# A change to a kernel

A Trainium2 kernel in raw Bass. Each change is traced through the code before it is run; then its result is given, and at the end why.

## The inputs

From the reference program:

~~~python
D_MODEL = 1024
BATCH = 1
SEQ = 512
DEPTH = 1
PLE_DIM = 256
MLA_HEADS = 4
QK_NOPE_DIM = 128
QK_ROPE_DIM = 64
QK_HEAD_DIM = QK_NOPE_DIM + QK_ROPE_DIM
V_HEAD_DIM = 128
Q_LORA_RANK = 256
KV_LORA_RANK = 128
ROPE_THETA = 10000.0
MLA_WIDTH = MLA_HEADS * V_HEAD_DIM
Q_BLOCK = 128
MLSTM_HEADS = 4
MLSTM_HEAD_DIM = 128
MLSTM_WIDTH = MLSTM_HEADS * MLSTM_HEAD_DIM
CONV_WIDTH = 4
CHUNK = 64
D_MIX = MLA_WIDTH + MLSTM_WIDTH
IN_SIZES = (Q_LORA_RANK, KV_LORA_RANK, QK_ROPE_DIM, MLSTM_WIDTH, MLSTM_WIDTH, MLSTM_WIDTH, MLSTM_WIDTH, MLSTM_HEADS, MLSTM_HEADS)
D_IN = sum(IN_SIZES)
D_FF = ((8 * D_MODEL + 3 * 256 - 1) // (3 * 256)) * 256
EPS = 1e-6
DIFF_HEADS = 4
DIFF_HEAD_DIM = 64
DIFF_WIDTH = DIFF_HEADS * 2 * DIFF_HEAD_DIM
FOX_HEADS = 8
FOX_HEAD_DIM = 64
FOX_WIDTH = FOX_HEADS * FOX_HEAD_DIM
MIX_WIDTH = DIFF_WIDTH + FOX_WIDTH
IN_COLS = 3 * DIFF_WIDTH + 3 * FOX_WIDTH + FOX_HEADS
D_FF_2 = 4 * D_MODEL
N_BUCKETS = 32
MAX_DISTANCE = 128
NEG = -1e30
def setup_inputs(seed=0):
    out = dict(first_inputs(seed))
    for name, value in second_inputs(seed + 1).items():
        if name != "x":
            out[name + "_2"] = value
    return out
def setup_inputs(seed=0):
    import zlib
    import numpy as np
    out = dict(_drawn_inputs(seed))
    spreads = {}
    factors = {'q_norm': 4.841,
     'kv_norm': 2.756,
     'conv_b': 14.835,
     'gate_bias_i': 200.0,
     'b_f_2': 48.032,
     'lam_q1_2': 200.0,
     'lam_k1_2': 4.229,
     'lam_q2_2': 120.336,
     'lam_k2_2': 21.592,
     'subln_g_2': 2.743,
     'mlstm_norm': 5.226}
    for name, (base, spread) in spreads.items():
        noise = np.random.default_rng([zlib.crc32(name.encode()), seed]).standard_normal(out[name].shape)
        drawn = base * np.exp(spread * noise) if base else spread * noise
        out[name] = __import__('jax').numpy.asarray(drawn.astype(out[name].dtype))
    for name, factor in factors.items():
        out[name] = (out[name] * factor).astype(out[name].dtype)
    return out
~~~

## The kernel

This version passes the check below. Parts that the changes do not touch are left out, as marked.

~~~python
import math
from contextlib import ExitStack
import numpy as np
import concourse.bass as bass
from concourse import mybir
F32 = mybir.dt.float32
F32R = mybir.dt.float32r
I32 = mybir.dt.int32
ALU = mybir.AluOpType
ACT = mybir.ActivationFunctionType
AXIS_X = mybir.AxisListType.X
P = 128
S = 512
ST = S // P
# ... lines 15 to 30 left out
DF_H, DF_D, FX_H, FX_D = 4, 64, 8, 64
# ... lines 32 to 77 left out
NORM_NO, SQ0, ADD0, RSTD0 = {}, {}, {}, {}
# ... lines 79 to 103 left out
HEADS = {"ml": ML_H, "mla": MLA_H, "df": DF_H, "fx": FX_H}
PER_UNIT = {"ml": (2, 1), "mla": (1, 1), "df": (2, 2), "fx": (1, 1)}
# ... lines 106 to 109 left out
FILLS = {"ml": {step: (key, 0, KD) for step, key in ((0, "mo2"), (1, "mo3"), (17, "cq0"), (18, "cq1"), (19, "ckv"), (20, "kpe"))},
         "mla": {0: ("qn1", 0, 2), 2: ("qn2", 0, 2), 4: ("qn3", 0, 2)},
         "df": (halves("dk1", 0, 1) | halves("dq2", 2, 3) | halves("dk2", 4, 5) | halves("dq3", 6, 7) | halves("dk3", 8, 9)
                | halves("fq0", 10, 11) | halves("fk0", 12, 13) | halves("gates2", 14, 15) | halves("fq1", 16, 17) | halves("fk1", 18, 19)),
         "fx": (halves("fq2", 1, 2) | halves("fk2", 4, 5) | halves("fq3", 7, 8) | halves("fk3", 10, 11)
                | eighth(0, 13) | eighth(1, 16) | eighth(2, 18) | eighth(3, 21) | eighth(4, 24) | eighth(5, 27) | eighth(6, 30) | eighth(7, 33))}
def fill_begun(a, step):
    f = FILLS[a].get(step)
    return f[0] if f and f[1] == 0 else None
def fill_ended(a, step):
    f = FILLS[a].get(step)
# ... lines 121 to 123 left out
SCORE0, EXP0, UNIT0, HEAD0 = {}, {}, {}, {}
_s = _e = _u = _h = 0
for _name in ATTN:
    SCORE0[_name], EXP0[_name], UNIT0[_name], HEAD0[_name] = _s, _e, _u, _h
    _s += HEADS[_name] * ST * PER_UNIT[_name][0]
    _e += HEADS[_name] * ST * PER_UNIT[_name][1]
    _u += HEADS[_name] * ST
    _h += HEADS[_name]
# ... lines 132 to 137 stand in the diff
PAIR_START, PAIR_COLS = (0, 3 * P), 11 * P
MIX_HI, MIX_LO, SET = 0, 8, 16
QH, QL, KH, KL, VH, VL, ROWS, SEL, BIAS = (SET + n for n in (0, 4, 8, 12, 16, 20, 24, 26, 12))
A_QPE, A_KH, A_KL, A_KPE_H, A_KPE_L, A_VH, A_VL = (SET + n for n in (8, 12, 16, 20, 21, 22, 26))
ARENA = SET + 30
# ... lines 143 to 157 left out
    return (df_tiles(h) if key[0] == "d" else FX_TILES[h])["low"]
PROB, MO, TMP, SSUM, SQ, RSTD, NTILES = 0, 4, 8, 10, 11, 13, 14
RANK_SQ = (PROB + 3, SQ + 1, MO + 2)
POS, TURNS = MO, MO + 1
# ... lines 162 to 168 stand in the diff
    h = (step - lag) // ST
    return h if step >= lag and (step - lag) % ST == 0 and h < HEADS[a] - (a == "ml") else None
def first_turn(it):
    return isinstance(it, int) and it == 0
def plan_psum(sem):
    uses, freed = {}, {}
    def use(key, bank, full, free, turns=1, step=0):
        uses[key] = (bank, freed.get(bank), full)
        freed[bank] = (free[0], free[1] + (turns - 1) * step)
# ... lines 178 to 185 left out
    def fill(key):
# ... lines 187 to 194 left out
            use(key, STAT_BANK, filled, split(key))
        elif key[:2] == "mo":
            use(key, STAT_BANK, slab(key), (sem.gate_in, int(key[2]) + 1))
        else:
# ... lines 199 to 204 stand in the diff
                stat(f"{a}{h}", sem.head_normed, tail + h)
            if fill_begun(a, step) and (a, step) not in DRAIN:
                fill(fill_begun(a, step))
        for u in range(HEADS[a] * ST):
            for j in range(per):
                n = SCORE0[a] + per * u + j
                if a == "ml" and j == 1:
                    free = (sem.gated, u + 1)
                else:
                    free = (sem.exp_done, EXP0[a] + PER_UNIT[a][1] * u + j + 1)
                use(("score", a, u, j), SCORE_BANKS[a][(per * u + j) % len(SCORE_BANKS[a])], (sem.score_ready, n + 1), free)
            n = UNIT0[a] + u
# ... lines 217 to 223 stand in the diff
        use(f"mv{t}", t, slab("mv", 3), split(f"mv{t}"))
    stat("attn_pre", sem.rstd_copied, 1)
    use("gates1", 4, slab("gates1"), (sem.gate_rows, 2))
# ... lines 227 to 232 left out
    attention("ml", 1)
# ... lines 234 to 246 left out
    attention("mla")
# ... lines 248 to 278 left out
    use(("stat", "df"), STAT_BANK, (sem.stat_ready, n + 1), (sem.root_done, n + 1))
    for t in range(ST):
        use(f"fv{t}", t + 3, slab("fv", 3), split(f"fv{t}"))
    for h in range(DF_H):
        filled = (sem.spread_ready, n + 1) if h == DF_H - 1 else (sem.df_spread, h + 1)
        use(("spread", f"df{h}"), DF_SPREAD_BANKS[h], filled, (sem.head_normed, ML_H + h + 1))
# ... lines 285 to 308 left out
    use(("last", 0), 4, (sem.part_done, 3), (sem.half_added, KD))
    use(("last", 1), 5, (sem.slab_used, NSLABS), (sem.half_added, KD + 1))
# ... lines 311 to 313 left out
class Semaphores:
    def __init__(self, new):
# ... lines 316 to 325 left out
        self.sq_done = new("sq_done")
# ... lines 327 to 355 left out
        self.exp_done = new("exp_done")
        self.gated = new("gated")
        self.probs_ready = new("probs_ready")
# ... lines 359 to 362 left out
        self.ctx_scaled = new("ctx_scaled")
        self.head_normed = new("head_normed")
        self.mix_hi = new("mix_hi")
        self.mix_lo = new("mix_lo")
# ... lines 367 to 410 left out
        self.part_done = new("part_done")
        self.group_done = new("group_done")
        self.df_spread = new("df_spread")
        self.df_stat = new("df_stat")
# ... lines 415 to 420 stand in the diff
        def sb(name, shape, dt):
            return ctx.enter_context(nc.sbuf_tensor(name, shape, dt))
        h_sb = sb("residual", [P, KD, S], F32)
        u_at = nc.sbuf_base
        u_hi, u_lo = sb("u_hi", [P, KD, S], F32R), sb("u_lo", [P, KD, S], F32R)
        arena_at = nc.sbuf_base
        arena = sb("arena", [P, ARENA, S], F32R)
        part = nc.alloc_sbuf_tensor_at("part", [P, KD, S], F32, offset=u_at + -u_at % 32)
        kept = nc.alloc_sbuf_tensor_at("kept", [P, DF_H, S], F32, offset=arena_at + -arena_at % 32 + (MIX_HI + 4) * S * 4)
        tiles_at = nc.sbuf_base
        tiles = sb("tiles", [P, NTILES, S], F32)
# ... lines 432 to 439 left out
        rowsum = sb("rowsum", [P, NEXP], F32)
        rowinv = negmax
# ... lines 442 to 447 left out
        bank = [ctx.enter_context(nc.psum_tensor(f"bank{n}", [P, S], F32)) for n in range(8)]
        ident = square[:, 0]
# ... lines 450 to 456 left out
        sem = Semaphores(lambda name: ctx.enter_context(nc.semaphore(name)))
        uses = plan_psum(sem)
        slab_loaded = [ctx.enter_context(nc.semaphore(f"slab_loaded{n}")) for n in range(2)]
        key_twice = [ctx.enter_context(nc.semaphore(f"key_twice{h}")) for h in range(DF_H)]
        fox_query_set = [ctx.enter_context(nc.semaphore(f"fox_query_set{p}")) for p in range(FX_H // 2)]
        fox_key_set = [ctx.enter_context(nc.semaphore(f"fox_key_set{p}")) for p in range(FX_H // 2)]
        fox_rows_set = [ctx.enter_context(nc.semaphore(f"fox_rows_set{h}")) for h in range(FX_H)]
        x_loaded = [ctx.enter_context(nc.semaphore(f"x_loaded{k}")) for k in range(KD)]
        def full(eng, key, it=0, step=0):
            b, _, (filled, value) = uses[key]
            eng.wait_ge(filled, at(value, it, step))
            return bank[b]
# ... lines 469 to 502 left out
        def fx_rows(h):
            return slice((h % 2) * FX_D, (h % 2 + 1) * FX_D), 4 + h // 2
        block = ctx.enter_context(nc.Block())
        @block.sync
        def _(sp):
# ... lines 508 to 521 left out
            def twice(h):
                sp.wait_ge(sem.operand_lo, SPLIT_NO[f"dk{h}"] + 1)
                for j in range(2):
                    own, other = head_rows(j), head_rows(1 - j)
                    for tile in (df_tiles(h)["k"][j], df_tiles(h)["low"][j]):
                        sp.dma_start(arena[other, tile].bitcast(F32), arena[own, tile].bitcast(F32)).then_inc(key_twice[h], 16)
            def fox_query(p):
                sp.wait_ge(sem.operand_hi, SPLIT_NO[f"fq{p}"] + 1)
                for j in range(2):
                    own = head_rows(j)
                    sp.dma_start(arena[own, FX_TILES[p]["one"][j]].bitcast(F32), arena[own, FX_TILES[p]["q"][j]].bitcast(F32)).then_inc(fox_query_set[p], 16)
            def fox_key(p):
                sp.wait_ge(sem.operand_hi, SPLIT_NO[f"fk{p}"] + 1)
                for j in range(2):
                    own, other = head_rows(j), head_rows(1 - j)
                    sp.dma_start(arena[other, FX_TILES[p]["k"][j]].bitcast(F32), arena[own, FX_TILES[p]["k"][j]].bitcast(F32)).then_inc(fox_key_set[p], 16)
            def fox_rows():
                sp.wait_ge(sem.operand_lo, SPLIT_NO["ncum"] + 1)
                for h in range(FX_H):
                    other = head_rows(1 - h % 2)
                    sp.dma_start(arena[other, FX_TILES[h // 2]["low"][h % 2]].bitcast(F32), forget_rows[other, :].bitcast(F32)).then_inc(fox_rows_set[h], 16)
# ... lines 543 to 571 left out
        def _(pool):
# ... lines 573 to 576 left out
            def sum_of_squares(name):
                for k in range(1, KD):
                    pool.wait_ge(sem.sq_done, SQ0[name] + k + 1)
# ... lines 580 to 591 left out
            for k in range(1, KD):
                pool.wait_ge(sem.sq_done, SQ0["pre_2"] + k + 1)
# ... lines 594 to 615 left out
        def _(pe):
            def claim(key):
                b, before, _ = uses[key]
                if before:
                    pe.wait_ge(*before)
                return bank[b]
# ... lines 622 to 681 left out
            def stat(name):
                o = claim(("stat", name))
                if name == "cq":
                    pe.wait_ge(sem.sq_done, SQ0[name] + 2)
# ... lines 686 to 693 left out
                if "post" in name or not ADDS[name]:
                    pe.wait_ge(sem.sq_done, SQ0[name] + SQUARES[name])
# ... lines 696 to 701 left out
            def spread(name):
# ... lines 703 to 705 left out
                for i in token_tiles(name):
                    last = pe.matmul(o[:, i * P:(i + 1) * P], rstds[:, RSTD0[name], i:i + 1].to_broadcast([P, P]), ident, start=True, stop=True)
                last.then_inc(sem.spread_ready, 1)
            def projection(key, first=0, end=KD):
                if first == 0:
                    claim(key)
# ... lines 712 to 716 left out
            def fx_fill(key, first, end):
# ... lines 718 to 721 left out
                if m == 0:
                    pe.wait_ge(sem.mix_lo, HEAD0["df"] + DF_H)
                o, slot = claim(key), arrived("out2a", m // 2)
                for k in range(KD // 2):
                    last = three(o[:, :], slab(0, slot, m % 2 * (KD // 2) + k), pair(MIX_HI + k, MIX_LO + k), k == 0, k == KD // 2 - 1)
                last.then_inc(sem.slab_used if m % 2 else sem.part_ready, 1)
            def attention(a, score, values, tail, fill=projection):
                units = HEADS[a] * ST
                for step in range(units + LAG_TAIL[a]):
                    v = step - LAG_T
# ... lines 732 to 738 stand in the diff
                        last.then_inc(sem.pT_ready, 1)
                    if step < units:
                        score(step, step // ST, step % ST)
                    v = step - LAG_PV
                    if 0 <= v < units and v % 2:
                        h, i = v // ST, v % ST
                        b, before, _ = uses[("ctx", a, h)]
                        if i == 1 and before:
                            pe.wait_ge(*before)
                        pe.wait_ge(sem.pT_lo, UNIT0[a] + v + 1)
# ... lines 749 to 767 left out
                        last.then_inc(sem.ctx_ready, 1)
                    if tail and at_head(a, step, LAG_HEAD + 1) is not None:
                        stat(f"{a}{at_head(a, step, LAG_HEAD + 1)}")
                    if tail and at_head(a, step, LAG_HEAD + 3) is not None:
# ... lines 772 to 777 stand in the diff
            tokens("mv", "mv", fresh=0, norm="attn_pre")
            features("gates1", arrived("gates1"), 0, [u(k) for k in range(KD)]).then_inc(sem.slab_used, 1)
            pe.wait_ge(sem.square_loaded, 16)
            spread("attn_pre")
# ... lines 782 to 786 left out
            o = claim("gate_cols")
# ... lines 788 to 794 left out
            pe.matmul(claim("bias")[0:DF_H, :], rel_bias, onehot, start=True, stop=True).then_inc(sem.bias_ready, 1)
            def ml_score(n, h, i):
                w = (i + 1) * P
                o = claim(("score", "ml", n, 0))
# ... lines 799 to 822 left out
            for i in range(ST):
                x = [part[:, 2, i * P:(i + 1) * P] for part in (u_hi, u_lo)]
                three(claim(f"v{i}")[:, :], x, slab(0, slot, 4, S), True, True).then_inc(sem.values_ready, 1)
# ... lines 826 to 857 left out
            pe.wait_ge(sem.mix_lo, 8)
# ... lines 859 to 951 left out
            attention("df", df_score, lambda h, j: pair(VH + j, VL + j, cols_=slice(h * P, (h + 1) * P)), False)
            def df_stats():
                o = claim(("stat", "df"))
                for h in range(DF_H):
                    pe.wait_ge(sem.sq_done, SQ0["df"] + h + 1)
# ... lines 957 to 959 left out
            def df_spreads():
                pe.wait_ge(sem.rstd_done, NORM_NO["df"] + 1)
                for h in range(DF_H):
                    o = claim(("spread", f"df{h}"))
                    for i in range(ST):
                        factor = rstds[:, RSTD0["df"] + h, i:i + 1].to_broadcast([P, P])
                        last = pe.matmul(o[:, i * P:(i + 1) * P], factor, ident, start=True, stop=True)
                    last.then_inc(sem.spread_ready if h == DF_H - 1 else sem.df_spread, 1)
            for n in range(KD // 2):
                slot = arrived("fv", n)
                for k in (2 * n, 2 * n + 1):
                    for i in range(ST):
                        o = claim(f"fv{i}") if k == 0 else bank[uses[f"fv{i}"][0]]
                        x = [part_[:, k, i * P:(i + 1) * P] for part_ in (u_hi, u_lo)]
                        last = three(o[:, :], x, slab(0, slot, (k % 2) * ST, S), k == 0, k == KD - 1)
                last.then_inc(sem.slab_used, 1)
                if n == 0:
# ... lines 977 to 982 stand in the diff
                p, j = h // 2, h % 2
                if i == 0:
                    pe.wait_ge(sem.operand_lo, SPLIT_NO[f"fk{p}"] + 1)
# ... lines 986 to 989 left out
                for queries, keys in (("q", "k"), ("one", "low")):
                    pe.matmul(o[:, 0:w], arena[:, FX_TILES[p][queries][j], i * P:w], arena[:, FX_TILES[p][keys][j], 0:w],
                              start=queries == "q", stop=False)
                pe.matmul(o[:, i * P:w], ident_r, mask_r, start=False, stop=True).then_inc(sem.score_ready, 1)
            attention("fx", fx_score, lambda h, j: pair(VH + j, VL + j, cols_=slice(h // 2 * P, (h // 2 + 1) * P)), False, fx_fill)
            pe.wait_ge(sem.mix_lo, 20)
            def ob(m, c, part_, between=None):
                s = OUT2B[m // 2]
                pe.wait_ge(sem.slab_lo, s + 1)
                o = claim(("ob", m, c))
                for k in range(KD // 2):
                    last = three(o[:, part_], slab(0, out_slot(OUT2B, m // 2), m % 2 * (KD // 2) + k), pair(MIX_HI + 4 + k, MIX_LO + 4 + k, cols_=part_), k == 0, k == KD // 2 - 1)
# ... lines 1002 to 1020 left out
            for half in range(2):
# ... lines 1022 to 1042 left out
                def down(it, tiles_=range(2), half=half):
                    for i in tiles_:
                        o = None
                        for n in range(2):
                            slot = arrived(f"down_{half}", 2 * i + n, it, 4)
                            if n == 0:
                                key = ("down", half, i)
                                free = sem.half_copied if half == 0 else sem.half_added
                                o = claim(key) if first_turn(it) else bank[uses[key][0]]
                                if not first_turn(it):
                                    pe.wait_ge(free, at(i + 1 - 2, it, 2))
# ... lines 1054 to 1078 left out
        def _(act):
            def slab_hi(s, it=0, step=0):
# ... lines 1081 to 1086 left out
                nc.scalar.activation(w_hi[:, s % 2], raw[:, s % 2], ACT.Copy).then_inc(sem.slab_hi, 1)
            def out_hi(slabs, m):
# ... lines 1089 to 1091 left out
                nc.scalar.activation(w_hi[:, out_slot(slabs, m)], raw[:, s % 2], ACT.Copy).then_inc(sem.slab_hi, 1)
            def aside_hi(s):
                act.wait_ge(slab_loaded[s % 2], (s // 2 + 1) * 16)
                nc.scalar.activation(aside(s, 0), raw[:, s % 2], ACT.Copy).then_inc(sem.slab_hi, 1)
            def operand_hi(name, dst, src, scale=1.0):
                nc.scalar.activation(dst, src, ACT.Copy, scale=scale).then_inc(sem.operand_hi, 1)
# ... lines 1098 to 1107 left out
            def square_into(name, k, src):
# ... lines 1109 to 1117 left out
                nc.scalar.activation(dst, src, ACT.Square).then_inc(sem.sq_done, 1)
            def pre_hi(r, ready, s, norm=None, gain=None, also=None):
                hi = arena if r == 2 else u_hi
                for k in range(KD):
# ... lines 1122 to 1124 left out
                    nc.scalar.activation(hi[:, k], h_sb[:, k], ACT.Copy, scale=col(gain, k) if gain else 1.0).then_inc(sem.u_hi, 1)
# ... lines 1126 to 1131 left out
            def pre_hi_by_parts(r, name, norm, gain, between):
                for c, part_ in enumerate(PARTS):
                    for k in range(KD):
                        act.wait_ge(sem.h_done, H0[name] + c * KD + k + 1)
                        nc.scalar.activation(u_hi[:, k, part_], h_sb[:, k, part_], ACT.Copy, scale=col(gain, k)).then_inc(sem.u_hi, 1)
                        between(c, k)
                        if c:
                            nc.scalar.activation(t(k), h_sb[:, k], ACT.Square).then_inc(sem.sq_done, 1)
            def rows_of_factors(name):
                nc.scalar.activation(t(RSTD), full(act, ("spread", name))[:, :], ACT.Copy).then_inc(sem.rstd_copied, 1)
# ... lines 1142 to 1146 left out
            def attention(a, softmax, head, filled=None):
                units = HEADS[a] * ST
                per = PER_UNIT[a][1]
                slots = 4
                for step in range(units + LAG_TAIL[a]):
                    v = step - LAG_EXP
                    if 0 <= v < units:
                        if a != "ml" and v >= slots:
                            act.wait_ge(sem.pT_ready, UNIT0[a] + v - slots + 1)
                        for j in range(per):
                            softmax(v, v // ST, v % ST, j)
                    v = step - LAG_T
                    if 0 <= v < units:
                        n = UNIT0[a] + v
                        w = (v % ST + 1) * P
                        o = full(act, ("pT", a, v))
                        if n >= 4:
                            act.wait_ge(sem.ctx_ready, n // 2 - 1)
                        nc.scalar.activation(transposed(0, v % ST), by_key_tile(o, w), ACT.Copy).then_inc(sem.pT_hi, 1)
                    if fill_ended(a, step - 1):
                        filled(fill_ended(a, step - 1))
                    key = fill_begun(a, step)
                    if key and key[:2] == "oa":
                        if int(key[2]) % 2 == 0:
                            slab_hi(SLAB0["out2a"] + int(key[2]) // 2)
                    elif key and a != "mla":
                        slab_hi(SLAB0[key])
                    head(step)
            def softmax_exp(a):
                def run(n, h, i, j):
                    e = EXP0[a] + PER_UNIT[a][1] * n + j
                    w = (i + 1) * P
                    act.wait_ge(sem.negmax_done, e - ML_H * ST + 1)
                    o = bank[uses[("score", a, n, j)][0]]
                    nc.scalar.activation(tiles[:, PROB + exp_slot(a, n, j), 0:w], o[:, 0:w], ACT.Exp, bias=negmax[:, e:e + 1],
                                         accum_out=rowsum[:, e:e + 1]).then_inc(sem.exp_done, 1)
                return run
# ... lines 1184 to 1234 left out
                        act.wait_ge(sem.pT_ready, UNIT0["ml"] + ML_H * ST)
# ... lines 1236 to 1245 left out
                nc.scalar.activation(tiles[:, PROB + exp_slot("ml", n, 0), 0:w], o[:, 0:w], ACT.Exp,
                                     bias=neg_m[:, i * ML_H + h:i * ML_H + h + 1]).then_inc(sem.exp_done, 1)
# ... lines 1248 to 1257 left out
                        act.wait_ge(sem.head_normed, (0 if a == "ml" else ML_H) + h + 1)
# ... lines 1259 to 1263 left out
                    act.wait_ge(sem.mix_lo, HEAD0["ml"] + h - 1)
# ... lines 1265 to 1295 left out
            def plain_head(a, rows):
                def run(step):
                    if a == "mla" and step == 2:
                        act.wait_ge(sem.head_normed, ML_H)
                        nc.scalar.activation(ar(MIX_HI + 4 + ML_H - 1), t(TMP + 1), ACT.Copy).then_inc(sem.mix_hi, 1)
                    h = at_head(a, step, LAG_HEAD)
                    if h is not None:
                        r, tile = rows(h)
                        nc.scalar.activation(arena[r, MIX_HI + tile], full(act, ("ctx", a, h))[r, :], ACT.Copy).then_inc(sem.mix_hi, 1)
                return run
            attention("mla", softmax_exp("mla"), plain_head("mla", lambda h: (slice(0, P), h)), mla_filled)
            def copy_and_square(name, norm, slabs, it):
                for i in range(2):
# ... lines 1309 to 1314 left out
                    nc.scalar.activation(t(SQ + i), o[:, :], ACT.Square).then_inc(sem.sq_done, 1)
                    nc.scalar.activation(tiles[:, m], o[:, :], ACT.Copy).then_inc(sem.out_copied, 1)
            nc.scalar.activation(root_table[:, :], col("one"), ACT.Sqrt)
            def out1(m, c, part_):
# ... lines 1319 to 1321 left out
                nc.scalar.activation(tiles[:, SQ + m % 2, part_], o[:, part_], ACT.Square).then_inc(sem.sq_done, 1)
                nc.scalar.activation(tiles[:, m, part_], o[:, part_], ACT.Copy).then_inc(sem.out_copied, 1)
# ... lines 1324 to 1344 left out
            def glu(it):
                for i in range(4):
# ... lines 1347 to 1354 left out
                    else:
                        act.wait_ge(sem.hidden_scaled, at(m + 1, it, 2))
                        nc.scalar.activation(arena[:, at(m, it, 2)], t(SQ + m), ACT.Copy).then_inc(sem.hidden_hi, 1)
# ... lines 1358 to 1372 left out
            def keep_projection(k):
                if k == 1:
                    slab_hi(SLAB0["proj"] + 1)
                for n in range(k + 1 if k else 0, min(k + 2, KD)):
                    act.wait_ge(sem.y_scaled, Y0["ffn_post"] + n + 1)
                    nc.scalar.activation(t(n), full(act, f"proj{n}")[:, :], ACT.Copy).then_inc(sem.proj_done, 1)
            pre_hi(2, lambda k: act.wait_ge(sem.h_done, H0["ffn_post"] + k + 1), SLAB0["ple"], also=keep_projection)
            def next_hi(k):
                act.wait_ge(sem.h_done, H0["ple"] + k + 1)
                nc.scalar.activation(u_hi[:, k], h_sb[:, k], ACT.Copy, scale=col("ln_attn_pre_2", k)).then_inc(sem.u_hi, 1)
                nc.scalar.activation(t(k), h_sb[:, k], ACT.Square).then_inc(sem.sq_done, 1)
# ... lines 1384 to 1421 left out
            e_row, l_row = tiles[0:FX_H, PROB + 1], tiles[0:FX_H, PROB + 2]
            nc.scalar.activation(e_row, e_row, ACT.Exp, scale=-1.0).then_inc(sem.act_step, 1)
            act.wait_ge(sem.act_step, 2)
            nc.scalar.activation(l_row, e_row, ACT.Ln, bias=cols[0:FX_H, COLS["one"]:COLS["one"] + 1]).then_inc(sem.forget_log, 1)
            for h in range(DF_H):
                act.wait_ge(sem.ctx_scaled, h + 1)
                if h >= 2:
                    act.wait_ge(sem.df_stat, h - 1)
                nc.scalar.activation(t(SQ + h % 2), kept[:, h], ACT.Square).then_inc(sem.sq_done, 1)
            slab_hi(SLAB0["fv"] + 1)
            n = NORM_NO["df"]
            o = full(act, ("stat", "df"))
            all_roots = roots[:, RSTD0["df"]:RSTD0["df"] + DF_H].rearrange("p h n -> p (h n)")
            nc.scalar.activation(all_roots, o[:, 0:DF_H * ST], ACT.Sqrt, scale=1.0 / P, bias=col("eps_down")).then_inc(sem.root_done, 1)
            act.wait_ge(sem.forget_cum, 1)
            nc.scalar.activation(forget_rows[0:FX_H, :], tiles[0:FX_H, PROB + 3], ACT.Copy)
            operand_hi("ncum", forget_rows[HALF:HALF + FX_H, :], tiles[0:FX_H, PROB + 3])
            slab_hi(SLAB0["fv"] + 2)
            for h in range(DF_H):
                act.wait_ge(sem.head_normed, ML_H + h + 1)
                nc.scalar.activation(ar(MIX_HI + h), t(TMP + h % 2), ACT.Copy).then_inc(sem.mix_hi, 1)
            slab_hi(SLAB0["fv"] + 3)
            tokens_hi("fv", VH, "pre_2")
            def fx_filled(key):
                if key[:2] != "oa":
                    projected_hi(key)
# ... lines 1448 to 1454 stand in the diff
                if m >= 2:
                    act.wait_ge(sem.ssum_done, ADD0["post_2"] + m)
                nc.scalar.activation(tiles[:, SQ + m % 2, part_], tiles[:, m, part_], ACT.Square).then_inc(sem.sq_done, 1)
            def late_ob(m):
                act.wait_ge(sem.out_summed, m + 1 + KD // 2)
                act.wait_ge(sem.ssum_done, ADD0["post_2_b"] + max(m - 5, 0))
                nc.scalar.activation(tiles[:, SQ + m % 2, LATE], tiles[:, m, LATE], ACT.Square).then_inc(sem.sq_done, 1)
# ... lines 1462 to 1492 left out
            for half in range(2):
                first = KF1 + half * HALF2
                def up(it, half=half, first=first):
                    for i in range(2):
# ... lines 1497 to 1501 left out
                        nc.scalar.activation(arena[:, at(i, it, 2)], t(SQ + i), ACT.Copy).then_inc(sem.hidden_hi, 1)
# ... lines 1503 to 1507 left out
                def down(it, tiles_=range(2), half=half):
                    for i in tiles_:
# ... lines 1510 to 1512 left out
                        if half == 0:
                            o = full(act, ("down", 0, i), it, 4)
                            nc.scalar.activation(tiles[:, m], o[:, :], ACT.Copy).then_inc(sem.half_copied, 1)
                        else:
# ... lines 1517 to 1519 left out
                            nc.scalar.activation(t(SQ + i), tiles[:, m], ACT.Square).then_inc(sem.sq_done, 1)
# ... lines 1521 to 1526 left out
            for c, (name, part_) in enumerate((("mlp_post_2", EARLY), ("mlp_post_2_b", LATE))):
                act.wait_ge(sem.half_added, KD + c)
                act.wait_ge(sem.ssum_done, ADD0["mlp_post_2"] + KD - 1)
                nc.scalar.activation(tiles[:, SQ + 1, part_], tiles[:, KD - 1, part_], ACT.Square).then_inc(sem.sq_done, 1)
                root(name, D)
        @block.vector
        def _(dve):
# ... lines 1534 to 1538 left out
            def tt(o, a, b, op):
                return nc.vector.tensor_tensor(o, a, b, op)
# ... lines 1541 to 1573 left out
            def add_square(name, k, it=0, step=0, before=0):
                dve.wait_ge(sem.sq_done, at(SQ0[name] + k + 1, it, step))
                if before or not isinstance(it, int):
                    dve.wait_ge(sem.ssum_done, at(ADD0[name] + before, it, step))
                tt(t(SSUM), t(SSUM), t(SQ + k % 2), ALU.add).then_inc(sem.ssum_done, 1)
            def add_part(name, n, m, part_):
                dve.wait_ge(sem.sq_done, SQ0[name] + n + 1)
                dve.wait_ge(sem.ssum_done, ADD0[name] + n + (not name.endswith("_b")))
                tt(tiles[:, SSUM, part_], tiles[:, SSUM, part_], tiles[:, SQ + m % 2, part_], ALU.add).then_inc(sem.ssum_done, 1)
            def add_all(name):
                for k in range(1, KD):
                    dve.wait_ge(sem.sq_done, SQ0[name] + k + 1)
                    if k > 1:
                        dve.wait_ge(sem.ssum_done, ADD0[name] + k - 1)
                    tt(t(PROB), t(PROB), t(k), ALU.add).then_inc(sem.ssum_done, 1)
# ... lines 1589 to 1591 left out
            def inverse_root(name):
                n = RSTD0[name]
                dve.wait_ge(sem.root_done, NORM_NO[name] + 1)
                if name != "df":
                    i = token_tiles(name)
                    own = slice(i[0], i[-1] + 1)
                    nc.vector.reciprocal(rstds[:, n, own], roots[:, n, own]).then_inc(sem.rstd_done, 1)
# ... lines 1599 to 1604 left out
            def pre_lo(k, r, s, norm=None, gain=None):
# ... lines 1606 to 1608 left out
                else:
                    low(arena[:, KD + k], h_sb[:, k], arena[:, k]).then_inc(sem.u_lo, 1)
# ... lines 1611 to 1616 left out
            def post_norm(name, gain, then):
                factor = rstd(name)
# ... lines 1619 to 1639 left out
            def post_norm_by_parts(name, gain, r, pre_gain, between):
                for c, part_ in enumerate(PARTS):
                    own = name + "_b" * c
                    factor = rstd(own)
# ... lines 1644 to 1670 left out
            def attention(a, normalise, maxima, head, taken, split=None):
                units = HEADS[a] * ST
                for step in range(units + LAG_TAIL[a]):
                    v = step - LAG_LO
                    if 0 <= v < units:
                        n = UNIT0[a] + v
                        w = (v % ST + 1) * P
                        dve.wait_ge(sem.pT_hi, n + 1)
                        low(transposed(1, v % ST), by_key_tile(bank[uses[("pT", a, v)][0]], w),
                            transposed(0, v % ST)).then_inc(sem.pT_lo, 1)
                    normalise(step, units)
                    key = fill_ended(a, step - 1)
                    if key and taken:
                        taken(key)
                    if maxima and step < units:
                        maxima(step)
                    if key and split:
                        split(key)
                    key = fill_begun(a, step)
                    if key and key[:2] == "oa":
                        if int(key[2]) % 2 == 0:
                            slab_lo(SLAB0["out2a"] + int(key[2]) // 2)
                    elif key and a != "mla":
                        slab_lo(SLAB0[key])
                    head(step)
            def row_maxima(a):
                per = PER_UNIT[a][1]
                def run(step):
                    w = (step % ST + 1) * P
                    for j in range(per):
                        e = EXP0[a] + per * step + j
                        o = full(dve, ("score", a, step, j))
                        nc.vector.tensor_reduce(negmax[:, e:e + 1], o[:, 0:w], AXIS_X, ALU.max,
                                                negate=True).then_inc(sem.negmax_done, 1)
                return run
            def softmax(a, normalise):
                per = PER_UNIT[a][1]
                def run(step, units):
                    v = step - LAG_NORM
                    if 0 <= v < units:
                        e = EXP0[a] + per * v
                        dve.wait_ge(sem.exp_done, e + per)
                        link(nc.vector.reciprocal(rowinv[:, e:e + per], rowsum[:, e:e + per]))
                        normalise(v, e, (v % ST + 1) * P).then_inc(sem.probs_ready, 1)
                return run
            def one_softmax(a):
                def run(v, e, w):
                    p = tiles[:, PROB + exp_slot(a, v, 0), 0:w]
                    return nc.vector.tensor_scalar(p, p, rowinv[:, e:e + 1], None, ALU.mult)
                return run
# ... lines 1721 to 1782 left out
                    dve.wait_ge(sem.pT_ready, UNIT0["ml"] + ML_H * ST - (key == "cq0"))
# ... lines 1784 to 1811 left out
                    dve.wait_ge(sem.pT_ready, UNIT0["ml"] + v - 1)
                p = tiles[:, PROB + prob_slot("ml", v), 0:w]
                stt(p, o[:, 0:w], 1.0, tiles[:, PROB + exp_slot("ml", v, 0), 0:w], ALU.mult, ALU.mult,
                    accum_out=rowsum[:, e:e + 1]).then_inc(sem.gated, 1)
# ... lines 1816 to 1821 left out
            def mix_low(a, h, r, tile, src):
                dve.wait_ge(sem.mix_hi, HEAD0[a] + h + 1)
                low(arena[r, MIX_LO + tile], src, arena[r, MIX_HI + tile]).then_inc(sem.mix_lo, 1)
            def ml_normed(h):
                factor = rstd(f"ml{h}")
# ... lines 1827 to 1869 left out
            factor = rstd("cq")
            for n in range(2):
                stt(t(PROB + n), t(PROB + n), col("q_norm", n), factor[:, :], ALU.mult, ALU.mult).then_inc(sem.rank_scaled, 1)
            factor = rstd("ckv")
# ... lines 1874 to 1906 left out
            def plain_head(a, rows_of):
                def run(step):
                    if a == "mla" and step == 1:
                        ml_normed(ML_H - 1)
                    if a == "mla" and step == 2:
                        mix_low("ml", ML_H - 1, slice(0, P), 4 + ML_H - 1, t(TMP + 1))
                    h = at_head(a, step, LAG_HEAD)
                    if h is not None:
                        r, tile = rows_of(h)
                        mix_low(a, h, r, tile, bank[uses[("ctx", a, h)][0]][r, :])
                return run
# ... lines 1918 to 1945 left out
            def hidden(m, tile, lo, first, it):
                dve.wait_ge(sem.hidden_hi, at(first + tile + 1, it, 2))
                low(arena[:, at(lo + tile, it, 2)], t(SQ + m), arena[:, at(tile, it, 2)]).then_inc(sem.hidden_lo, 1)
            def glu(it):
                for i in range(4):
# ... lines 1951 to 1959 left out
                    if i % 2 == 0:
                        if not first_turn(it):
                            dve.wait_ge(sem.hidden_lo, at(m - 1, it, 2))
                        tt(t(TMP + m), o[:, :], t(RSTD), ALU.mult).then_inc(sem.gate_scaled, 1)
                    else:
                        tt(t(SQ + m), o[:, :], t(RSTD), ALU.mult).then_inc(sem.up_scaled, 1)
                        dve.wait_ge(sem.up_scaled, at(m + 1, it, 2))
                        dve.wait_ge(sem.silu_done, at(m + 1, it, 2))
                        tt(t(SQ + m), t(SQ + m), t(TMP + m), ALU.mult).then_inc(sem.hidden_scaled, 1)
# ... lines 1969 to 1992 left out
            def ple(m):
# ... lines 1994 to 1997 left out
                tt(gate, gate, t(m), ALU.mult).then_inc(sem.ple_scaled, 1)
                dve.wait_ge(sem.ple_scaled, m + 1)
                tt(h_sb[:, m], h_sb[:, m], gate, ALU.add).then_inc(sem.h_done, 1)
# ... lines 2001 to 2010 left out
            def projected(key):
# ... lines 2012 to 2015 left out
                tt(t(TMP), o[:, :], t(RSTD), ALU.mult).then_inc(sem.projected, 1)
# ... lines 2017 to 2035 left out
                p0, p1 = (tiles[:, PROB + exp_slot("df", v, j), 0:w] for j in range(2))
# ... lines 2037 to 2039 left out
            def df_head(step):
                h = at_head("df", step, LAG_HEAD)
                if h is not None:
                    o = full(dve, ("ctx", "df", h))
                    link(nc.vector.tensor_scalar(kept[:, h], o[:, :], DOWN, CLAMP, ALU.mult, ALU.min))
                    nc.vector.tensor_scalar(kept[:, h], kept[:, h], -CLAMP, None, ALU.max).then_inc(sem.ctx_scaled, 1)
            rows = slice(0, FX_H)
            raw_f = tiles[rows, TMP + 1]
            def df_taken(key):
# ... lines 2049 to 2051 left out
                tt(raw_f, full(dve, key)[rows, :], tiles[rows, RSTD], ALU.mult).then_inc(sem.forget_in, 1)
# ... lines 2053 to 2056 left out
            dve.wait_ge(sem.ctx_ready, UNIT0["fx"] // 2)
# ... lines 2058 to 2061 left out
            nc.vector.tensor_copy(forget_rows[:, :], col("zero").to_broadcast([P, S]))
# ... lines 2063 to 2069 left out
            inverse_root("df")
            dve.wait_ge(sem.operand_hi, SPLIT_NO["ncum"] + 1)
            low(forget_rows[GATE_F_ROW:GATE_F_ROW + FX_H, :], f, forget_rows[rows, :])
            low(forget_rows[HALF + GATE_F_ROW:HALF + GATE_F_ROW + FX_H, :], f, forget_rows[rows, :]).then_inc(sem.operand_lo, 1)
            slab_lo(SLAB0["fv"] + 2)
            def df_normed(h):
                factor = full(dve, ("spread", f"df{h}"))
                stt(t(TMP + h % 2), kept[:, h], sub_gain[:, 0:1], factor[:, :], ALU.mult, ALU.mult).then_inc(sem.head_normed, 1)
            df_normed(0)
            df_normed(1)
            for h in range(DF_H):
                mix_low("df", h, slice(0, P), h, t(TMP + h % 2))
                if h + 2 < DF_H:
                    dve.wait_ge(sem.mix_lo, HEAD0["df"] + h + 1)
# ... lines 2084 to 2096 stand in the diff
                if m == 0:
                    dve.wait_ge(sem.part_kept, KD)
                tt(tiles[:, m, part_], o[:, part_], part[:, m, part_], ALU.add).then_inc(sem.out_summed, 1)
            every = slice(0, S)
# ... lines 2101 to 2142 left out
            for half in range(2):
                first = KF1 + half * HALF2
                def up(it, half=half, first=first):
                    for i in range(2):
# ... lines 2147 to 2162 left out
                        tt(t(SQ + i), t(TMP + i), t(TMP + i), ALU.mult).then_inc(sem.hidden_scaled, 1)
# ... lines 2164 to 2169 left out
                def down(it, tiles_=range(2), half=half):
                    for i in tiles_:
                        for n in range(2):
                            slab_lo(SLAB0[f"down_{half}"] + 2 * i + n, it, 4)
                        if half == 1:
                            o = full(dve, ("down", 1, i), it, 4)
                            m = at(i, it, 2)
                            tt(tiles[:, m], tiles[:, m], o[:, :], ALU.add).then_inc(sem.half_added, 1)
# ... lines 2178 to 2184 left out
            def last_sum(c, part_):
                o = full(dve, ("last", c))
                tt(tiles[:, KD - 1, part_], tiles[:, KD - 1, part_], o[:, part_], ALU.add).then_inc(sem.half_added, 1)
# ... lines 2188 to 2190 left out
            for c, (name, part_) in enumerate((("mlp_post_2", EARLY), ("mlp_post_2_b", LATE))):
                factor = rstd(name)
                for k in range(KD):
                    if c == 0 and k == 3:
                        last_sum(1, LATE)
                    stt(tiles[:, k, part_], tiles[:, k, part_], col("ln_mlp_post_2", k), factor[:, part_], ALU.mult, ALU.mult).then_inc(sem.y_scaled, 1)
                    if k not in BY_POOL:
                        dve.wait_ge(sem.y_scaled, Y0[name] + k + 1)
                        tt(h_sb[:, k, part_], h_sb[:, k, part_], tiles[:, k, part_], ALU.add).then_inc(sem.h_done, 1)
# ... lines 2200 to 2319 left out
~~~

## The check

Each version is built for the chip and then run in the instruction-level simulator with its race detector on. The run must end, and the outputs must be finite and agree with the reference within bounds. A version can fail by a data race, a semaphore race, a deadlock, NaN or inf, wrong values, a read of memory that it has not written, or a refusal by the build. The simulator fills memory that was never written with NaN and refuses most reads of bytes that still belong to an earlier tile.

## Change 1, to the kernel above

~~~diff
--- before.py
+++ after.py
@@ -132,6 +132,7 @@
 NEXP = _e
 LAG_EXP, LAG_NORM, LAG_T, LAG_LO, LAG_PV = 1, 2, 3, 4, 5
 LAG_HEAD = LAG_PV + ST
+LAG_FACTOR = LAG_HEAD - 3
 LAG_TAIL = {"ml": LAG_PV + 1, "mla": LAG_PV + 1, "df": LAG_PV + 1, "fx": LAG_PV + 1}
 DF_SPREAD_BANKS = (0, 1, 2, 7)
 CONVERT_BEFORE = {1: 7, 2: 8, 4: 9, 6: 10, 8: 11, 10: 12}
@@ -162,7 +163,7 @@
 SIN, COS = POS, TURNS
 PT_BANKS, STAT_BANK = (3, 4), 7
 SCORE_BANKS = {"ml": (0, 1, 2, 6), "mla": (0, 1, 2), "df": (0, 1, 2, 6), "fx": (0, 1, 2)}
-CTX_BANKS = {"ml": (5,), "mla": (5, 6), "df": (5,), "fx": (5, 6)}
+CTX_BANKS = {"ml": (5,), "mla": (5, 6), "df": (5,), "fx": (5,)}
 def at(n, it, per):
     return it * per + n
 def at_head(a, step, lag):
@@ -199,6 +200,9 @@
             use(key, STAT_BANK, slab(key), (sem.projected, PROJECTED.index(key) + 1))
     def attention(a, tail=None):
         per, _ = PER_UNIT[a]
+        if a == "fx":
+            for h in range(FX_H):
+                use(("factor", h), 6, (sem.fox_factor, h + 1), (sem.fox_kept, h + 1))
         for step in range(HEADS[a] * ST + LAG_TAIL[a]):
             if tail and at_head(a, step, LAG_HEAD + 1) is not None:
                 h = at_head(a, step, LAG_HEAD + 1)
@@ -217,7 +221,7 @@
             use(("pT", a, u), PT_BANKS[n % 2], (sem.pT_ready, n + 1), (sem.pT_lo, n + 1))
             if u % ST == ST - 1:
                 n = HEAD0[a] + u // ST
-                free = {"ml": (sem.sq_done, SQ0.get(f"ml{u // ST}", 0) + 1), "df": (sem.ctx_scaled, u // ST + 1)}
+                free = {"ml": (sem.sq_done, SQ0.get(f"ml{u // ST}", 0) + 1), "df": (sem.ctx_scaled, u // ST + 1), "fx": (sem.fox_scaled, u // ST + 1)}
                 use(("ctx", a, u // ST), CTX_BANKS[a][u // ST % len(CTX_BANKS[a])], (sem.ctx_ready, (UNIT0[a] + u + 1) // 2), free.get(a, (sem.mix_lo, n + 1)))
     use("lambda", 4, (sem.lambda_ready, 1), (sem.lambda_exp, 1))
     for t in range(ST):
@@ -415,6 +419,10 @@
         self.sel_set = new("sel_set")
         self.bias_near = new("bias_near")
         self.fox_query = new("fox_query")
+        self.fox_inverse = new("fox_inverse")
+        self.fox_factor = new("fox_factor")
+        self.fox_kept = new("fox_kept")
+        self.fox_scaled = new("fox_scaled")
 def build(nc, xT, pT_in, pos_in, cols_in, square_in, onehot_in, relb_in, stream, out):
     scratch = nc.dram_tensor("bias_rows", [DF_H, S], F32, kind="Internal").ap()
     with ExitStack() as ctx:
@@ -732,7 +740,10 @@
                     if 0 <= v < units:
                         i = v % ST
                         o = claim(("pT", a, v))
-                        pe.wait_ge(sem.probs_ready, UNIT0[a] + v + 1)
+                        if a == "fx":
+                            pe.wait_ge(sem.exp_done, EXP0["fx"] + v + 1)
+                        else:
+                            pe.wait_ge(sem.probs_ready, UNIT0[a] + v + 1)
                         src = PROB + prob_slot(a, v)
                         for j in range(i + 1):
                             last = pe.transpose(o[:, j * P:(j + 1) * P], tiles[:, src, j * P:(j + 1) * P], ident)
@@ -772,6 +783,8 @@
                         spread(f"{a}{at_head(a, step, LAG_HEAD + 3)}")
                     if step in FILLS[a]:
                         fill(*FILLS[a][step])
+                    if a == "fx" and at_head("fx", step, LAG_FACTOR) is not None:
+                        fox_factor(at_head("fx", step, LAG_FACTOR))
             pe.wait_ge(sem.lambda_product, 1)
             pe.matmul(claim("lambda")[:, 0:2], col("one")[0:DF_D].to_broadcast([DF_D, P]), lam_prod[0:DF_D, :], start=True,
                       stop=True).then_inc(sem.lambda_ready, 1)
@@ -977,6 +990,12 @@
                     df_stats()
                 elif n == 1:
                     df_spreads()
+            def fox_factor(h):
+                o, e = claim(("factor", h)), EXP0["fx"] + h * ST
+                pe.wait_ge(sem.fox_inverse, h + 1)
+                for i in range(ST):
+                    last = pe.matmul(o[:, i * P:(i + 1) * P], rowinv[:, e + i:e + i + 1].to_broadcast([P, P]), ident, start=True, stop=True)
+                last.then_inc(sem.fox_factor, 1)
             def fx_score(n, h, i):
                 w = (i + 1) * P
                 o = claim(("score", "fx", n, 0))
@@ -1448,7 +1467,19 @@
                     return
                 m = int(key[2])
                 nc.scalar.activation(part[:, m], full(act, key)[:, :], ACT.Copy).then_inc(sem.part_kept, 1)
-            attention("fx", softmax_exp("fx"), plain_head("fx", fx_rows), fx_filled)
+            def fox_head(step):
+                h = at_head("fx", step, LAG_FACTOR + 1)
+                if h is not None:
+                    r, tile = fx_rows(h)
+                    if h:
+                        act.wait_ge(sem.mix_lo, HEAD0["fx"] + h)
+                    nc.scalar.activation(tiles[r, TMP + 1], full(act, ("factor", h))[r, :], ACT.Copy).then_inc(sem.fox_kept, 1)
+                h = at_head("fx", step, LAG_HEAD)
+                if h is not None:
+                    r, tile = fx_rows(h)
+                    act.wait_ge(sem.fox_scaled, h + 1)
+                    nc.scalar.activation(arena[r, MIX_HI + tile], tiles[r, TMP + 1], ACT.Copy).then_inc(sem.mix_hi, 1)
+            attention("fx", softmax_exp("fx"), fox_head, fx_filled)
             nc.scalar.activation(root_table[:, :], col("one"), ACT.Sqrt)
             def ob(m, c, part_):
                 act.wait_ge(sem.out_summed, m + 1 + c * KD // 2)
@@ -2084,13 +2115,31 @@
                     df_normed(h + 2)
             slab_lo(SLAB0["fv"] + 3)
             tokens_lo("fv", VH, VL, "pre_2")
+            def fox_inverse(step, units):
+                v = step - LAG_NORM
+                if 0 <= v < units and v % ST == ST - 1:
+                    e = EXP0["fx"] + v + 1 - ST
+                    dve.wait_ge(sem.exp_done, e + ST)
+                    nc.vector.reciprocal(rowinv[:, e:e + ST], rowsum[:, e:e + ST]).then_inc(sem.fox_inverse, 1)
+            def fox_head(step):
+                h = at_head("fx", step, LAG_HEAD)
+                if h is not None:
+                    r, _ = fx_rows(h)
+                    o = full(dve, ("ctx", "fx", h))
+                    dve.wait_ge(sem.fox_kept, h + 1)
+                    tt(tiles[r, TMP + 1], o[r, :], tiles[r, TMP + 1], ALU.mult).then_inc(sem.fox_scaled, 1)
+                if h != FX_H - 1:
+                    h = at_head("fx", step, LAG_HEAD + 1)
+                if h is not None:
+                    r, tile = fx_rows(h)
+                    mix_low("fx", h, r, tile, tiles[r, TMP + 1])
             def fx_taken(key):
                 if key[:2] != "oa":
                     projected(key)
             def fx_split(key):
                 if key[:2] != "oa":
                     projected_lo(key)
-            attention("fx", softmax("fx", one_softmax("fx")), row_maxima("fx"), plain_head("fx", fx_rows), fx_taken, fx_split)
+            attention("fx", fox_inverse, row_maxima("fx"), fox_head, fx_taken, fx_split)
             clear_sum("post_2")
             def ob(m, c, part_):
                 o = full(dve, ("ob", m, c))
~~~

### Trace

1. Hunks in order.
- Adds `LAG_FACTOR = LAG_HEAD - 3` = 6.
- `CTX_BANKS["fx"]` shrinks from (5, 6) to (5,).
- The plan adds eight `("factor", h)` uses on bank 6, released by `fox_kept`.
- fx contexts are now released by `fox_scaled`.
- Four semaphores are added.
- PE transposes for fx wait on `exp_done` instead of `probs_ready`.
- PE calls `fox_factor(h)` at LAG_FACTOR. It is four matmuls of `rowinv` columns against `ident`.
- ACT gets a new `fox_head`: factor to `tiles[r, TMP + 1]`, later that tile to MIX_HI.
- DVE gets `fox_inverse` (four columns at once) and a new `fox_head` (multiply, then `mix_low`). The in-place normalisation is gone.

2. Algebra. Each context column is a token. The matmul gives o[m, n] = sum over k of rowinv[k] * ident[k, n] = rowinv[n], so column block i carries the inverses of token tile i. Multiplying `o[r, :]` by it equals normalising the rows before the transpose. The exponentials are at most 1 because the bias is the negated maximum, so nothing overflows. The column index is `e = EXP0["fx"] + h * ST` on PE. On DVE v = 4h+3 gives EXP0 + 4h. They agree.

3. Head schedule, units = 32, steps 0 to 37.
- `fox_inverse` on DVE: step 4h+5 (5, 9, ... 33).
- `fox_factor` on PE: 4h+6 (6 ... 34).
- Factor copy on ACT: 4h+7 (7 ... 35).
- Multiply on DVE and high copy on ACT: 4h+9 (9 ... 37).
- `mix_low`: 4h+10 for heads 0 to 6 (10 ... 34). Head 7 would need step 38, which does not exist. At step 37, h stays 7 because `if h != FX_H - 1` is false, so `mix_low` runs there. On idle steps h is None and is recomputed. All eight increments arrive, so `pe.wait_ge(sem.mix_lo, 20)` is met.

4. Does the raw exponential reach PE soundly? ACT writes `PROB + exp_slot(a, n, j)` and PE reads `PROB + prob_slot(a, v)`. Their bodies are left out. The old path normalised in place at `exp_slot` and PE read it at `prob_slot`, so they name the same fx tile. The wait `EXP0["fx"] + v + 1` is exactly unit v's increment. Reuse: for v = 4 ACT waits `pT_ready` >= UNIT0+1, the transpose of unit 0. Read-after-write and write-after-read both have waits.

5. `rowinv = negmax` is an alias. Could the reciprocal destroy a maximum still needed? For head 0 it writes EXP0..EXP0+3 after `dve.wait_ge(sem.exp_done, e + ST)`, when all four Exp instructions reading those biases have completed. Row maxima then being produced are for units 5 and up, in other columns. The last head writes EXP0+28..+31 after the final Exp. PE reads after `fox_inverse` >= h+1, and nothing printed rewrites those columns.

6. Bank 6. Before fx the plan places `fv3` on it (t + 3), so factor 0 waits for `split("fv3")`. Factor 1 waits for `fox_kept` >= 1, factor 7 for >= 7. Score banks are 0, 1, 2, pT banks 3 and 4, context 5 and the visible fills 7. Although all eight uses are entered before the loop, PE claims them in that order. Any later user of bank 6 inherits `fox_kept` >= 8. The omitted oa branch of `fill` does not show its bank; the old plan already had fx contexts on 6. Starting each 128-column block with `start=True` clears bits only, not data, by the Trainium skill's PSUM page, and no block accumulates later.

7. Bank 5 now serves every fx context. Head 0 waits for `split("fv2")`. Head h starts at PE step 4h+6 (v = 4h+1) and waits for `fox_scaled` >= h, due in DVE step 4h+5. For h = 1 that is step 9, which needs `fox_kept` 1 (ACT step 7), `ctx_ready` (PE step 8) and the score of step 9, which PE issues in its own step 9. All precede PE step 10. For h = 7, DVE step 33 precedes PE step 34. `fox_scaled` covers the only PSUM reader, since ACT now reads the SBUF tile.

8. Cycle between ACT and DVE? At step 9 ACT waits for `fox_scaled` 1 at the end of its step. DVE first needs `pT_hi` of unit 5 (ACT step 8), the exponential of unit 7 (ACT step 8), and fq3's handling. The fill ends at step 8, and ACT's `filled(...)` stands before `head(step)`. At fill-begin steps `slab_hi` also precedes `head(step)`. So DVE reaches the multiply. At step 11 ACT waits for `mix_lo` >= HEAD0+1, from DVE step 10, which needs ACT's step 9 only. At step 37 DVE's `mix_low(7)` waits for ACT's high copy, which waits for the multiply issued just before. No circle.

9. PE's wait for `fox_inverse` 1 at the end of step 6 needs DVE step 5, whose increment needs ACT's Exp of unit 3 (ACT step 4). PE's score at step 6 has already been issued. Factor 1 at step 10 also needs `fox_kept` 1 from ACT step 7. It closes, and in the last trip (34) `fox_kept` 7 comes from ACT step 31.

10. `TMP + 1` lifetime. Head 0's copy at ACT step 7 has no `mix_lo` wait. Could the df `mix_low` for head 3 still be reading `t(TMP + 1)`? That DVE instruction is ahead of `fox_inverse`, and ACT's copy waits for `fox_factor`, which waits for `fox_inverse` 1. The DVE queue is strict FIFO by the Trainium skill, and the passing code's `operand_lo` increment covers two successive `low` writes the same way. ACT's own df read is earlier on ACT, and that df `mix_low` waits for its `mix_hi`. Between fx heads, `act.wait_ge(sem.mix_lo, HEAD0["fx"] + h)` waits for head h-1's last read. The printed projection uses `t(TMP)`, tile 8, not tile 9. Parts of `projected` and `projected_hi` are left out and cannot be checked for tile 9.

11. Same-engine hazard: DVE writes `tiles[r, TMP + 1]`, then `mix_low` reads it. By the Trainium skill the drain alone does not protect this. The wait on `mix_hi` does, because ACT increments it only after `fox_scaled` >= h+1. The in-place multiply reads ACT's factor after `fox_kept` >= h+1.

12. Operand legality. The multiply has one PSUM input and one SBUF input, with fp32 output to SBUF. Partitions start at 0 or 64 for all of them. `low` takes arena and tile rows in the same quadrant. The factor matmul has the form of the existing `spread`, with a broadcast stationary operand and `ident`. PE's `fox_factor` is defined before `attention("fx", ...)` runs. Four more semaphores look modest. The total sits in omitted lines.

13. Removed `probs_ready` increments in fx: the only printed waiter is the PE branch, now bypassed. The removed `link(...)` has its body left out. Nothing printed ties another engine to its count.

14. Weighing. No printed access lacks an order, and counts match at first, middle and last trips. The riskiest new access is ACT's first write of `TMP + 1` after df, closed by `pe.wait_ge(sem.fox_inverse, h + 1)` together with `full(act, ("factor", h))`. What remains is omitted use of tile 9 or the link counter. The version is expected to pass.

Verdict before the run: it passes the check (chance of passing: 88 in 100).

### Result

The version passed the check. It also gave the right result on a Trainium2 chip.

## Why change 1 passed

A near version deadlocked:

~~~text
DeadlockException: Deadlock detected!
simulate(): machine quiescent with 19 timeline(s) still parked — deadlock:
  core 0 I-10087: parked on SemWait { wait: SyncWait { sync_type: semaphore, id: 193, ant_name: Some("rest_ready"), wait_mode: sem_ge_imm, wait_value: Some(1), wait_reg: None }, receive_overhead_ns: 11 }
  core 0 I-10695: parked on SemWait { wait: SyncWait { sync_type: semaphore, id: 101, ant_name: Some("slab_lo"), wait_mode: sem_ge_reg, wait_value: None, wait_reg: Some("SP_tmp_210") }, receive_overhead_ns: 0 }
[cut]
~~~

From that version to this one:

~~~diff
--- before.py
+++ after.py
@@ -2129,5 +2129,6 @@
                     dve.wait_ge(sem.fox_kept, h + 1)
                     tt(tiles[r, TMP + 1], o[r, :], tiles[r, TMP + 1], ALU.mult).then_inc(sem.fox_scaled, 1)
-                h = at_head("fx", step, LAG_HEAD + 1)
+                if h != FX_H - 1:
+                    h = at_head("fx", step, LAG_HEAD + 1)
                 if h is not None:
                     r, tile = fx_rows(h)
~~~

The easiest place to break is head 7's low half. `LAG_HEAD` is 9 and the fx loop has 32 + 6 = 38 steps, 0 to 37. The new `mix_low` normally runs at `LAG_HEAD + 1`, step 4h + 10, which for head 7 is step 38 and does not exist. The multiply for head 7 runs at step 37. There `if h != FX_H - 1:` keeps h at 7, so `mix_low` follows in the same step. On every other step h is recomputed, so each head gets exactly one `mix_low`.

The near version always recomputed h. Only heads 0 to 6 incremented `mix_lo`, leaving it one short of the 20 in `pe.wait_ge(sem.mix_lo, 20)`. PE could not start the `ob` half of the output projection; the `oa` half runs as fills inside the fx loop. The printed waits, on `rest_ready` and `slab_lo`, are likely downstream of that stall. The message is cut and does not name the PE wait. The deciding rule comes from the code: every count waited for must be reached by increments that are issued, and a stage inside a loop issues them only at steps in the loop's range.

The in-step `mix_low` is safe because it waits for `mix_hi`, which ACT raises only after `fox_scaled`. Before the change, `plain_head` ran both halves at `LAG_HEAD`, so head 7 fell on step 37 without a special case.

The trace in hindsight. The forecast was right. Step 3 decided it: it placed head 7 at step 38, saw that the loop ends at 37, and closed it with `if h != FX_H - 1`, reaching the 20 that PE needs. The near run supports that count. One detail of step 8 is too narrow: DVE step 10 does not need ACT's step 9 only. The fill `fk3` begins at step 10, so DVE issues `slab_lo` for it before `head(step)`, and that low half needs the high half that ACT writes with `slab_hi` in its own step 10. ACT step 10 still precedes the wait at ACT step 11, so the conclusion that there is no circle stands. Step 4 inferred `exp_slot` and `prob_slot` from left-out bodies. Steps 6, 10, 12 and 13 left open the oa fill bank, uses of tile 9, the semaphore total and the `link` body. Step 10 also leaned on FIFO order and on what the passing code does for the first write of `TMP + 1`. The pass shows that none of these doubts broke the check in the simulator, and the chip result was right too.

To carry over. When a pipelined loop's stage is moved to a later lag, compute the last item's step against the loop's final step, and recount the increments against the wait that follows the loop.
